# A change to a kernel

A Trainium2 kernel in raw Bass. Each change is traced through the code before it is run; then its result is given, and at the end why.

## The inputs

From the reference program:

~~~python
D_MODEL = 1024
BATCH = 1
SEQ = 512
DEPTH = 1
CHUNK = 64
N_PREV_CHUNKS = 8
BAND_CHUNKS = N_PREV_CHUNKS + 1
N_HEADS = 16
HEAD_DIM = 64
D_ATTN = N_HEADS * HEAD_DIM
D_CONV = D_MODEL
CONV_WIDTH = 3
MAX_REL = 256
D_FF = 4 * D_MODEL
N_BRANCHES = 2
EPS = 1e-6
NEG_INF = -1e30
DEPTH_2 = 2
F32 = jnp.float32
N_MIXERS = 4
GRID_W = 64
MEM_LEN = 256
NORM_EPS = 1e-6
ATT_HEADS = 16
ATT_KV_HEADS = 4
ATT_HEAD_DIM = D_MODEL // ATT_HEADS
ATT_Q_W = ATT_HEADS * ATT_HEAD_DIM
ATT_KV_W = ATT_KV_HEADS * ATT_HEAD_DIM
ROPE_THETA = 10000.0
WINDOW = 128
ATT_BLOCK = 128
NA_ROWS_MAX = 8
NA_COLS = 16
NA_QCOLS = 16
NA_KCOLS = NA_QCOLS + NA_COLS
X_HEADS = 4
X_HEAD_DIM = 128
X_W = X_HEADS * X_HEAD_DIM
HG_KEY_DIM = 128
HG_HEADS = D_MODEL // HG_KEY_DIM
HG_VAL_DIM = D_MODEL // HG_HEADS
HG_W = HG_HEADS * HG_KEY_DIM
HG_CHUNK = 16
SSM_INNER = 2 * D_MODEL
SSM_HEAD_DIM = 64
SSM_HEADS = SSM_INNER // SSM_HEAD_DIM
SSM_GROUPS = 8
SSM_HEADS_PER_GROUP = SSM_HEADS // SSM_GROUPS
def setup_inputs(seed=0):
    out = dict(first_inputs(seed))
    for name, value in second_inputs(seed + 1).items():
        if name != "x":
            out[name + "_2"] = value
    return out
def setup_inputs(seed=0):
    import zlib
    import numpy as np
    out = dict(_drawn_inputs(seed))
    spreads = {}
    factors = {'q_norm_g': 8.0,
     'k_norm_g': 8.0,
     'conv_b': 4.901,
     'b_gate': 8.0,
     'mem_norm_g_2': 4.602,
     'a_sink_2': 8.0,
     'b_lb_logits_2': 60.632,
     'ffn_conv_b_2': 4.283,
     'b_norm_g_2': 8.0}
    for name, (base, spread) in spreads.items():
        noise = np.random.default_rng([zlib.crc32(name.encode()), seed]).standard_normal(out[name].shape)
        drawn = base * np.exp(spread * noise) if base else spread * noise
        out[name] = jnp.asarray(drawn.astype(out[name].dtype))
    for name, factor in factors.items():
        out[name] = (out[name] * factor).astype(out[name].dtype)
    return out
~~~

## The kernel

This version passes the check below. Parts that the changes do not touch are left out, as marked.

~~~python
from contextlib import ExitStack, contextmanager
import numpy as np
import concourse.bass as bass
from concourse import mybir
F32 = mybir.dt.float32
F32R = mybir.dt.float32r
ALU = mybir.AluOpType
ACT = mybir.ActivationFunctionType
P = 128
T = 512
D = 1024
DT = D // P
BLOCKS = T // P
EPS = 1e-6
NEG = -1e30
RING = 4
SLOT_TILES = 8
BANKS = 4
HEADS, HEAD_DIM, CHUNK, MAX_REL = 16, 64, 64, 256
# ... lines 20 to 22 left out
MEM = 256
KV_HEADS = 4
X_HEADS = 4
FF2 = 2816 // P
HG_HEADS, HG_CHUNK = 8, 16
CHUNKS = T // HG_CHUNK
BLOCK_CHUNKS = P // HG_CHUNK
LEAD = {"qkv", "up0", "memkv", "a_in", "a_out", "ffn_in0", "b_in", "b_out", "ffn_in1"}
# ... lines 31 to 38 stand in the diff
_at = 0
for _name, _n in [
# ... lines 41 to 61 left out
class Stage:
    def __init__(self, name, cbs, kt, first_slot, first_cb, prev):
        self.name, self.cbs, self.kt = name, cbs, kt
        self.first_slot, self.first_cb, self.prev = first_slot, first_cb, prev
        self.slots = cbs * kt // SLOT_TILES
        self.lead = name in LEAD
        self.free = None
# ... lines 69 to 74 left out
    def bank(self, c):
        return (self.first_cb + c) % BANKS
class Order:
    def __init__(self, eng, own):
        self.eng, self.own, self.count, self.last = eng, own, {}, None
        self.it = self.lo = None
        self.per, self.base = {}, {}
    def wait(self):
        if self.last is not None:
            self.eng.wait_ge(*self.last)
    def __call__(self, ins, sem=None):
        sem = self.own if sem is None else sem
        ins.then_inc(sem, 1)
        self.count[sem] = self.count.get(sem, 0) + 1
        if self.it is None:
            self.last = (sem, self.count[sem])
        else:
            per = self.per[sem]
            self.last = (sem, self.it * per + (self.count[sem] - self.lo * per))
# ... lines 94 to 97 left out
        self.last = None
        before = dict(self.count)
# ... lines 100 to 112 left out
def column(buf, i):
    if isinstance(i, int):
        return buf[:, i:i + 1]
# ... lines 116 to 121 stand in the diff
        self.v, self.out_part, self.out_cols, self.last, self.dst = v, out_part, out_cols, last, dst
        self.heads_bias = heads_bias
def build(nc, stream, x_in, mem_in, consts_in, rope_in, params_in, masks_in, ext_in, out):
    stages = {}
    slot = cb = 0
    prev = None
    for name, cbs, kt in STAGES:
# ... lines 129 to 134 left out
    with ExitStack() as ctx:
        def sem(name):
            return ctx.enter_context(nc.semaphore(name))
        KB = 1024
        base = (nc.sbuf_base + 63) // 64 * 64
        def sb(name, shape, offset, dtype=F32):
            return nc.alloc_sbuf_tensor_at(name, [P] + list(shape), dtype, offset=base + offset)
# ... lines 142 to 145 left out
        h_hi = sb("h_hi", [DT, T], 64 * KB, F32R)
        h_lo = sb("h_lo", [DT, T], 80 * KB, F32R)
# ... lines 148 to 153 left out
        small = {}
# ... lines 155 to 165 left out
        rstd_in = sb("rstd_in", [T], at)
# ... lines 167 to 169 left out
        def ar(name, shape, kb, dtype=F32):
            return sb(name, shape, arena + int(kb * KB), dtype)
# ... lines 172 to 174 left out
        normed = ar("normed", [2, T], 76)
# ... lines 176 to 180 left out
        v_feat = ar("v_feat", [2, T], 64)
        toeplitz = ar("toeplitz", [2, T], 80)
        probs = ar("probs", [4, T], 84)
        probs_t = ar("probs_t", [2, T], 92)
# ... lines 185 to 191 left out
        mem = ar("mem", [DT, MEM], 80)
        mem_k = [ar(f"mem_k{i}", [X_HEADS, MEM], 80 + 8 * i) for i in range(2)]
        mem_v = [ar(f"mem_v{i}", [MEM // P, X_HEADS * P], 84 + 8 * i) for i in range(2)]
# ... lines 195 to 200 stand in the diff
        xq = ar("xq", [X_HEADS, T], 48)
        probs2 = ar("probs2", [4, T], 56)
        probs2_t = ar("probs2_t", [2, T], 64)
# ... lines 204 to 208 left out
        hg_in = [ar(f"hg_in{i}", [5, T], 24 + 10 * i) for i in range(2)]
# ... lines 210 to 218 left out
        rstd_head = ar("rstd_head", [T], 88)
# ... lines 220 to 223 left out
        def const(name, n=P):
            c = CONST_COLS[name]
            return consts[:, c:c + n]
        def param(name, i=0):
            c = PARAM_COLS[name]
            if isinstance(i, int):
                return params[:, c + i:c + i + 1]
            return params[:, bass.ds(i + c, 1)]
        acc = [ctx.enter_context(nc.psum_tensor(f"acc{i}", [P, T], F32)) for i in range(BANKS)]
        ps_s = [ctx.enter_context(nc.psum_tensor(f"ps_s{i}", [P, T], F32)) for i in range(2)]
        ps_t = ctx.enter_context(nc.psum_tensor("ps_t", [P, T], F32))
        ps_o = ctx.enter_context(nc.psum_tensor("ps_o", [P, T], F32))
        small_in = sem("small_in")
        mem_loaded = sem("mem_loaded")
        loaded = [sem(f"loaded{i}") for i in range(RING)]
        bias_in = [sem(f"bias_in{i}") for i in range(2)]
        hi_made = sem("hi_made")
        split_made = sem("split_made")
        slot_done = sem("slot_done")
        for s in stages.values():
            s.free = sem(f"free_{s.name}")
# ... lines 245 to 247 left out
        h_ready = sem("h_ready")
        o_ready = sem("o_ready")
# ... lines 250 to 259 left out
        v_ready = sem("v_ready")
# ... lines 261 to 294 left out
        units1, units_win, units_x = [], [], [[], []]
        for h in range(HEADS):
            off = HEAD_DIM * (h % 2)
            for t in range(BLOCKS):
                units1.append(Unit(
# ... lines 300 to 302 left out
                    out_part=off, out_cols=(t * P, (t + 1) * P), last=h % 2 == 1 and t == BLOCKS - 1,
                    dst=o_all[:, h // 2, :], heads_bias=(h, t == 0)))
            kv = 2 * (h // 8) + h % 2
            for t in range(BLOCKS):
                lo, hi = max(0, t - 1), min(BLOCKS, t + 2)
                m = CONST_COLS["win_mask"] + (lo - t + 1) * P
                units_win.append(Unit(
# ... lines 310 to 312 left out
                    out_part=off, out_cols=(t * P, (t + 1) * P), last=h % 2 == 1 and t == BLOCKS - 1,
                    dst=o2[:, h // 2, :]))
        for layer in range(2):
            for h in range(X_HEADS):
                for t in range(BLOCKS):
# ... lines 318 to 324 stand in the diff
            sp.dma_start(params[:], params_in).then_inc(small_in, 16)
            sp.dma_start(consts[:], consts_in).then_inc(small_in, 16)
# ... lines 327 to 331 left out
            with sp.Fori(1, n_slots // RING, 1) as it:
                for s in range(RING):
                    sp.wait_ge(split_made, it * RING + (s + 1 - RING))
# ... lines 335 to 340 left out
        def _(pool):
            def split(it, s):
                pool.wait_ge(loaded[s], it * 16 + 16)
                if not isinstance(it, int):
                    pool.wait_ge(slot_done, it * RING + (s + 1 - RING))
                raw = w_raw[:, s, :]
                hi = w_hi[:, s, :, :].rearrange("p t n -> p (t n)")
                lo = w_lo[:, s, :, :].rearrange("p t n -> p (t n)")
                nc.gpsimd.tensor_tensor(hi, raw, small["zero"][:].to_broadcast([P, D]), ALU.add).then_inc(hi_made, 1)
                pool.wait_ge(hi_made, it * RING + (s + 2))
                nc.gpsimd.tensor_tensor(lo, raw, f32(hi), ALU.subtract).then_inc(split_made, 1)
            nc.gpsimd.memset(small["zero"][:], 0.0).then_inc(hi_made, 1)
# ... lines 353 to 366 left out
        def _(pe):
# ... lines 368 to 373 left out
            def three_passes(st, ps, s, t, x_hi, x_lo, k, cols):
                hi, lo = w_hi[:, s, t, :], w_lo[:, s, t, :]
                nc.tensor.matmul(ps, hi, x_hi[:, k, 0:cols], start=(k == 0), stop=False)
                nc.tensor.matmul(ps, hi, x_lo[:, k, 0:cols], start=False, stop=False)
                mm = nc.tensor.matmul(ps, lo, x_hi[:, k, 0:cols], start=False, stop=(k == st.kt - 1))
                if t == SLOT_TILES - 1:
                    mm.then_inc(slot_done, 1)
            def bank_free(st, c):
                if isinstance(c, int) and c < BANKS:
                    if st.prev is not None:
                        pe.wait_ge(st.prev.free, st.prev.cbs - BANKS + c + 1)
                else:
                    pe.wait_ge(st.free, c - (BANKS - 1))
            def products(st, it, body, j, x_hi, x_lo, cols=T, ready=None):
                bank_free(st, it * body + j)
                for k in range(st.kt):
                    tile = j * st.kt + k
                    if tile % SLOT_TILES == 0:
                        pe.wait_ge(split_made, it * (body * st.kt // SLOT_TILES) + (st.first_slot + tile // SLOT_TILES + 1))
                    if ready is not None:
# ... lines 394 to 410 stand in the diff
                products(st, 0, st.cbs, c, x_hi, x_lo, cols, ready)
            def looped(st, body, x_hi, x_lo, ready=None, then=None):
                if st.lead:
                    lead(st, x_hi, x_lo, ready, then)
                else:
                    for j in range(body):
                        products(st, 0, body, j, x_hi, x_lo, T, ready if j == 0 else None)
                assert body % BANKS == 0 and body * st.kt // SLOT_TILES % RING == 0 and (body == BANKS or not st.lead)
                with pe.Fori(1, st.cbs // body, 1) as it:
                    for j in range(body):
                        products(st, it, body, j, x_hi, x_lo)
            def waits_for(sem_, first):
                return lambda k: pe.wait_ge(sem_, first + k + 1)
            def sum_square(i, tiles, ones, cols=T, sq=square):
                if i == 0:
                    n["rms"] += 1
                    take_t(rms_ready, n["rms"])
                pe.wait_ge(sq_ready, n["sq"] + 1)
# ... lines 429 to 439 stand in the diff
                pe.wait_ge(st.free, c + 1)
                for b in range(blocks):
                    mm = nc.tensor.transpose(ps_t[:, b * P:(b + 1) * P], src[:, b * P:(b + 1) * P], const("ident"))
                mm.then_inc(vt_done, 1)
            def rotate(st, i):
                take_t(rope_done, i + 1)
# ... lines 446 to 452 stand in the diff
                        return
                    u = units[i]
                    if u0 + i >= 2:
                        pe.wait_ge(s_used, u0 + i - 1)
                    nc.tensor.matmul(ps_s[(u0 + i) % 2][:, 0:u.width], u.q, u.k, start=True, stop=True).then_inc(s_ready, 1)
                def turn(i):
# ... lines 459 to 461 left out
                    src = p[:, (u0 + i) % 4, :]
# ... lines 463 to 465 left out
                def weigh(i):
# ... lines 467 to 476 left out
                    if u.last:
                        n["o"] += 1
# ... lines 479 to 493 stand in the diff
                block_at(st, c, h_hi, h_lo)
                for i in plan[c]:
                    sum_square(0, 1, const("pair_ones"))
                if c > 2 * DT:
                    transpose_v(st, c - 1, v_feat[:, (c - 1) % 2, :])
# ... lines 499 to 505 stand in the diff
            def proj(it):
                first = isinstance(it, int)
                for j in range(4):
                    if j % 2 == 0:
                        products(st, it, 4, j, o_hi1, o_lo1, ready=waits_for(o_ready, 0) if first and j == 0 else None)
                    else:
                        products(st, it, 4, j, y_hi, y_lo, ready=waits_for(y_ready, 0) if first and j == 1 else None)
            proj(0)
            with pe.Fori(1, st.cbs // 4, 1) as it:
                proj(it)
# ... lines 516 to 552 stand in the diff
                block_at(st, c, h_hi, h_lo)
                for i in plan[c]:
                    rotate(st, i)
                if 11 <= c <= 12:
# ... lines 557 to 575 stand in the diff
                def own(d, bank, at):
                    for b in range(BLOCKS):
# ... lines 578 to 580 left out
                def level(d, i, bank, at):
                    half = HG_CHUNK << i
# ... lines 583 to 614 left out
            def head_updates(h, d):
                bank = ps_s[1 - d]
                pe.wait_ge(v_ready, v0 + h + 1)
                pe.wait_ge(hg_s, 3 * h + 2 + d)
                pe.wait_ge(hg_ke, 2 * h + d + 1)
                for b in range(BLOCKS - 1):
                    src = b + d
# ... lines 622 to 624 left out
            def head_out(h):
                pe.wait_ge(hg_chain, h + 1)
                pe.wait_ge(o_taken, n["o"])
                for b in range(BLOCKS):
# ... lines 629 to 634 left out
                    for i, (left, right) in enumerate(parts):
                        mm = nc.tensor.matmul(ps_o[:, cols], left, right, start=(i == 0), stop=(i == len(parts) - 1))
# ... lines 637 to 644 stand in the diff
                    head_updates(h - 1, 1)
                head_in(h + 1, 1)
# ... lines 647 to 657 left out
                head_in(h + 1, 4)
# ... lines 659 to 667 stand in the diff
            n = {"sq": 0, "rms": 0, "unit": 0}
            def squared(src, cols=T, sq=square):
                bufs = sq.shape[1]
                if n["sq"] >= bufs:
                    act.wait_ge(sq_used, n["sq"] - bufs + 1)
                nc.scalar.activation(sq[:, n["sq"] % bufs, 0:cols], src, ACT.Square).then_inc(sq_ready, 1)
                n["sq"] += 1
            def root(sums, scale, eps, cols=T, dst=rms):
                act.wait_ge(sq_used, sums)
                if n["rms"]:
                    act.wait_ge(rms_used, n["rms"])
                nc.scalar.activation(dst[:, 0:cols], ps_t[:, 0:cols], ACT.Sqrt, scale=scale, bias=eps).then_inc(rms_ready, 1)
                n["rms"] += 1
            def norm(src, sem_, first, cols=T, sq=square):
                for i in range(DT):
# ... lines 683 to 689 stand in the diff
                        return
                    u, b = units[i], (u0 + i) % 4
                    act.wait_ge(s_used, u0 + i + 1)
                    nc.scalar.activation(p[:, b, 0:u.width], p[:, b, 0:u.width], ACT.Exp, scale=-1.0,
                                         bias=small["neg_max"][:, b:b + 1],
                                         accum_out=small["row_sum"][:, b:b + 1]).then_inc(p_ready, 1)
                    if u.sink is not None:
                        nc.scalar.activation(small["sink_exp"][:, b:b + 1], u.sink[0], ACT.Exp,
                                             bias=small["neg_max"][:, b:b + 1]).then_inc(sink_ready, 1)
                    if u.heads_bias is not None and i >= BLOCKS:
                        load_bias(i + BLOCKS)
                def take(i):
# ... lines 702 to 705 left out
                    nc.scalar.activation(p_t[:, b, 0:u.width], ps_t[:, 0:u.width], ACT.Copy).then_inc(pt_ready, 1)
                def load_bias(i):
# ... lines 708 to 710 left out
                    if h >= 2:
                        act.wait_ge(s_used, u0 + i - BLOCKS)
# ... lines 713 to 717 left out
                exps(1)
# ... lines 719 to 724 stand in the diff
            for i in range(DT):
                squared(x_res[:, i, :])
            root(DT, 1.0 / D, small["eps_d"][:])
            st = stages["qkv"]
            for c in range(2 * DT + 1):
                if c < 2 * DT:
                    act.wait_ge(st.free, c + 1)
                    squared(qk[:, c, :])
                if c:
# ... lines 734 to 764 stand in the diff
                if 0 <= h < HG_HEADS:
                    act.wait_ge(st.free, X_HEADS + 5 * h + j + 1)
                    t_ = hg_in[h % 2][:, j, :]
                    nc.scalar.activation(t_, t_, func).then_inc(done, 1)
            def head_in(h):
                for j in (2, 3):
                    head_act(h, j, ACT.Sigmoid, hg_sig)
                head_act(h, 0, ACT.Silu, hg_silu_q)
                head_act(h - 1, 4, ACT.Silu, hg_silu_g)
# ... lines 774 to 784 left out
            for h in range(HG_HEADS):
# ... lines 786 to 803 left out
                nc.scalar.activation(hg_v[:].rearrange("p b n -> p (b n)"), ps_t[:], ACT.Copy).then_inc(v_ready, 1)
# ... lines 805 to 816 left out
        def _(dve):
            step = Order(dve, dve_own)
            n = {"rms": 0, "v": 0, "unit": 0, "sink": 0, "vbuf": 0}
            def split(src, hi, lo, sem_, gain=None):
                step.wait()
                if gain is None:
                    step(nc.vector.tensor_copy(hi, src))
                    step.wait()
                    step(nc.vector.tensor_tensor(lo, src, f32(hi), ALU.subtract), sem_)
                else:
                    step(nc.vector.tensor_scalar(hi, src, gain, None, ALU.mult))
                    step.wait()
                    step(nc.vector.scalar_tensor_tensor(lo, src, gain, f32(hi), ALU.mult, ALU.subtract), sem_)
            def invert_rms(dst, src=rms, cols=T):
                n["rms"] += 1
# ... lines 832 to 839 stand in the diff
                for i in range(DT):
# ... lines 841 to 851 left out
            def scaled(st, c, dst, factor=None):
                cols = dst.shape[-1]
                dve.wait_ge(slot_done, st.made(c))
                step.wait()
                src, by = acc[st.bank(c)][:, 0:cols], rstd_in[:, 0:cols]
                if factor is None:
# ... lines 858 to 874 stand in the diff
                    dve.wait_ge(s_ready, u0 + i + 1)
# ... lines 876 to 905 left out
                top(0)
# ... lines 907 to 912 stand in the diff
                n["unit"] += len(units)
            for dst, value in [("eps_d", EPS), ("eps_q", HEAD_DIM * EPS), ("eps_v", EPS)]:
# ... lines 915 to 939 left out
            plan = lagged(st.cbs, BANKS, 2 * DT)
            for c in range(st.cbs):
# ... lines 942 to 948 stand in the diff
                    step(nc.vector.scalar_tensor_tensor(qk[:, i, :], qk[:, i, :], param("q_g") if i < DT else
                                                        small["k_g8"][:], rstd[:], ALU.mult, ALU.mult), qk_ready)
# ... lines 951 to 953 left out
            for d in range(2):
# ... lines 955 to 959 left out
                step.wait()
# ... lines 961 to 967 stand in the diff
                w = [param("conv_w", 8 * k + i) for k in range(3)]
                scaled(st, 3 * i, cg)
# ... lines 970 to 1005 left out
            for half in range(2):
                st = stages[f"up{half}"]
                for i in range(HALF):
# ... lines 1009 to 1011 left out
                    step(nc.vector.scalar_tensor_tensor(t_, acc[st.bank(i)][:], 0.0, rstd_in[:], ALU.max, ALU.mult), st.free)
# ... lines 1013 to 1034 stand in the diff
                def conv(i):
                    g, t_ = hid_tmp[:, i, :], ffn_tmp[:, i % 2, :]
# ... lines 1037 to 1045 left out
                def hidden(i):
                    up, t_ = hid_tmp[:, i, :], ffn_tmp[:, i % 2, :]
                    scaled(st, 2 * i + 1, up)
                    dve.wait_ge(gelu_ready, layer * FF2 + i + 1)
# ... lines 1050 to 1055 left out
                st = stages[f"ffn_out{layer}"]
                for i in range(DT):
# ... lines 1058 to 1069 stand in the diff
            plan = lagged(st.cbs, BANKS, 10)
            for c in range(st.cbs):
                if c < 10:
# ... lines 1073 to 1079 stand in the diff
                    dst = q_win[:, i, :] if i < DT else k_win[:, i - DT, :]
                    dve.wait_ge(rope_rot, i + 1)
# ... lines 1082 to 1084 left out
                    step(nc.vector.tensor_tensor(dst, dst, rope[:, 0, :], ALU.mult))
                    step.wait()
# ... lines 1087 to 1101 stand in the diff
            by_chunk = lambda ap: ap.rearrange("p (c t) -> p c t", t=HG_CHUNK)
            key, qd, grow, qb = (hg_key_f, hg_key_b), (hg_qd_f, hg_qd_b), (hg_grow_f, hg_grow_b), (hg_qb_f, hg_qb_b)
            small_of = lambda name, d: small[name + "_" + "fb"[d]]
            for t_ in [*hg_level_k, end_f, end_b]:
                step.wait()
# ... lines 1107 to 1115 stand in the diff
                    i = 8 * d + h
                    dve.wait_ge(hg_sig, 2 * h + d + 1)
# ... lines 1118 to 1186 left out
            def head_scores(h, part):
                dve.wait_ge(hg_st, 3 * h + part + 1)
                into = [hg_s_f, hg_s_b]
                def keep(d, level, bank, at, done=None):
# ... lines 1191 to 1197 left out
                    else:
                        half = HG_CHUNK << (level - 1)
                        spans = P // half // 2
                        dst = into[d][:].rearrange("p b (s x t) -> p b s x t", x=2, t=half)[:, :, :, 1 - d, :]
                        src = bank[:, at:at + T // 2].rearrange("p (b s t) -> p b s t", b=BLOCKS, t=half)
# ... lines 1203 to 1217 left out
            def head_states(h):
                for d, state in enumerate([hg_state_f, hg_state_b]):
# ... lines 1220 to 1222 left out
                    for i in range(BLOCKS - 1):
# ... lines 1224 to 1228 left out
                        else:
                            over = b + d
                            step(nc.vector.scalar_tensor_tensor(state[:, b, :], state[:, b + 2 * d - 1, :], blk[:, over:over + 1],
                                                                u_[:, b, :], ALU.mult, ALU.add), done)
# ... lines 1233 to 1245 stand in the diff
                head_queries(h)
                if h:
# ... lines 1248 to 1255 left out
                head_scores(h, 1)
                head_in(h + 1, 4)
# ... lines 1258 to 1263 stand in the diff
    k, n = w.shape
    return w.reshape(k // P, P, n // P, P).transpose(2, 0, 1, 3).reshape(-1, P, P)
# ... lines 1266 to 1271 left out
def shape_constants():
# ... lines 1273 to 1275 left out
    half = HEAD_DIM // 2
# ... lines 1277 to 1296 left out
def layout(a):
# ... lines 1298 to 1301 left out
    win = blocks["w_in"]
    conv = [win[24 + 8 * part + i] for i in range(DT) for part in (1, 2, 0)]
# ... lines 1304 to 1310 stand in the diff
    b_in = [b_in[40 + i] for i in range(X_HEADS)] + [b_in[8 * part + h] for h in range(HG_HEADS) for part in range(5)]
    def ffn_in(layer):
        return weight_tiles(a["ffn_w_in_2"][layer]).reshape(2, FF2, DT, P, P).transpose(1, 0, 2, 3, 4)
# ... lines 1314 to 1322 stand in the diff
        if name in LEAD:
            lead = tiles[at:at + BANKS * kt]
# ... lines 1325 to 1348 left out
~~~

## The check

Each version is built for the chip and then run in the instruction-level simulator with its race detector on. The run must end, and the outputs must be finite and agree with the reference within bounds. A version can fail by a data race, a semaphore race, a deadlock, NaN or inf, wrong values, a read of memory that it has not written, or a refusal by the build. The simulator fills memory that was never written with NaN and refuses most reads of bytes that still belong to an earlier tile.

## Change 1, to the kernel above

~~~diff
--- before.py
+++ after.py
@@ -31,8 +31,7 @@
 STAGES = [
     ("qkv", 24, 8), ("conv", 24, 8), ("gate", 16, 8), ("proj", 16, 8), ("out", 8, 8),
     ("up0", HALF, 8), ("down0", 8, HALF), ("up1", HALF, 8), ("down1", 8, HALF),
-    ("memkv", 16, 8),
-    ("a_in", 16, 8), ("a_out", 8, 12), ("ffn_in0", 2 * FF2, 8), ("ffn_out0", 8, FF2),
+    ("a_in", 16, 8), ("memkv", 16, 8), ("a_out", 8, 12), ("ffn_in0", 2 * FF2, 8), ("ffn_out0", 8, FF2),
     ("b_in", 44, 8), ("b_out", 8, 12), ("ffn_in1", 2 * FF2, 8), ("ffn_out1", 8, FF2),
 ]
 PARAM_COLS = {}
@@ -116,6 +115,12 @@
     return buf[:, bass.ds(i, 1)]
 def f32(ap):
     return ap.bitcast(F32)
+class Joined:
+    def __init__(self, first, tiles, second):
+        self.first, self.tiles, self.second = first, tiles, second
+    def __getitem__(self, index):
+        _, k, cols = index
+        return self.first[:, k, cols] if k < self.tiles else self.second[:, k - self.tiles, cols]
 class Unit:
     def __init__(self, q, k, width, bias, scale, sink, v, out_part, out_cols, last, dst, heads_bias=None):
         self.q, self.k, self.width, self.bias, self.scale, self.sink = q, k, width, bias, scale, sink
@@ -195,6 +200,7 @@
         o2 = ar("o2", [12, T], 0)
         o_lo2 = ar("o_lo2", [12, T], 0, F32R)
         o_hi2 = ar("o_hi2", [12, T], 24, F32R)
+        o_hi3 = Joined(ar("o_hi_x", [X_HEADS, T], 24, F32R), X_HEADS, sb("o_hi_heads", [HG_HEADS, T], 80 * KB, F32R))
         q_win = ar("q_win", [DT, T], 24)
         k_win = ar("k_win", [2, T], 40)
         v_win = ar("v_win", [BLOCKS, KV_HEADS * HEAD_DIM], 44)
@@ -318,7 +324,12 @@
                     units_x[layer].append(Unit(
                         q=xq[:, h, t * P:(t + 1) * P], k=mem_k[layer][:, h, :], width=MEM, bias=small["zero"][:].to_broadcast([P, MEM]),
                         scale=float(P) ** -0.5, sink=None, v=[mem_v[layer][:, b, h * P:(h + 1) * P] for b in range(MEM // P)],
-                        out_part=0, out_cols=(t * P, (t + 1) * P), last=t == BLOCKS - 1, dst=o2[:, DT + h, :]))
+                        out_part=0, out_cols=(t * P, (t + 1) * P), last=t == BLOCKS - 1,
+                        dst=o2[:, h + (0 if layer else DT), :]))
+        MEM_SUMS, MEM_LEAD = 2, 4
+        mem_turn = lambda c: MEM_LEAD + DT + 1 + 3 * (c - BANKS)
+        A_OUT_TURNS = [2, 3, 4, 5, 6, 7, 8, 9, 10, 12, 15]
+        B_IN_TURNS = [1, 4, 7, 10, 13]
         block = ctx.enter_context(nc.Block())
         @block.sync
         def _(sp):
@@ -394,17 +405,19 @@
                         ready(k)
                     three_passes(st, acc[st.bank(j)][:, 0:cols], (st.first_slot + tile // SLOT_TILES) % RING,
                                  tile % SLOT_TILES, x_hi, x_lo, k, cols)
-            def lead(st, x_hi, x_lo, ready, then=None, cols=T):
+            def lead_step(st, k, x_hi, x_lo, cols=T):
+                for c in range(BANKS):
+                    tile = k * BANKS + c
+                    if k == 0:
+                        bank_free(st, c)
+                    if tile % SLOT_TILES == 0:
+                        pe.wait_ge(split_made, st.first_slot + tile // SLOT_TILES + 1)
+                    three_passes(st, acc[st.bank(c)][:, 0:cols], (st.first_slot + tile // SLOT_TILES) % RING,
+                                 tile % SLOT_TILES, x_hi, x_lo, k, cols)
+            def lead(st, x_hi, x_lo, ready, then=None):
                 for k in range(st.kt):
                     ready(k)
-                    for c in range(BANKS):
-                        tile = k * BANKS + c
-                        if k == 0:
-                            bank_free(st, c)
-                        if tile % SLOT_TILES == 0:
-                            pe.wait_ge(split_made, st.first_slot + tile // SLOT_TILES + 1)
-                        three_passes(st, acc[st.bank(c)][:, 0:cols], (st.first_slot + tile // SLOT_TILES) % RING,
-                                     tile % SLOT_TILES, x_hi, x_lo, k, cols)
+                    lead_step(st, k, x_hi, x_lo)
                     if then is not None:
                         then(k)
             def block_at(st, c, x_hi, x_lo, ready=None, cols=T):
@@ -429,11 +442,9 @@
                 nc.tensor.matmul(ps_t[:, 0:cols], ones, sq[:, n["sq"] % sq.shape[1], 0:cols],
                                  start=(i == 0), stop=(i == tiles - 1)).then_inc(sq_used, 1)
                 n["sq"] += 1
-            def input_norm(cols=T):
-                def then(k):
-                    for i in [k] if k < 5 else range(5, DT) if k == 5 else []:
-                        sum_square(i, DT, const("ones"), cols)
-                return then
+            def input_norm(k):
+                for i in [k] if k < 5 else range(5, DT) if k == 5 else []:
+                    sum_square(i, DT, const("ones"))
             def transpose_v(st, c, src, blocks=BLOCKS):
                 n["v"] += 1
                 take_t(v_ready, n["v"])
@@ -446,7 +457,7 @@
                 pe.wait_ge(st.free, i + 1)
                 src = q_win[:, i, :] if i < DT else k_win[:, i - DT, :]
                 nc.tensor.matmul(ps_t[:], const("rot"), src, start=True, stop=True).then_inc(rope_rot, 1)
-            def attention(units, p, p_t):
+            def attention(units, p, p_t, also):
                 u0 = n["unit"]
                 def scores(i):
                     if i >= len(units):
@@ -479,15 +490,17 @@
                 for i in range(3):
                     scores(i)
                 for i in range(len(units)):
+                    scores(i + 3)
                     turn(i)
-                    scores(i + 3)
                     if i:
                         weigh(i - 1)
+                    for work in also.get(i, []):
+                        work()
                 weigh(len(units) - 1)
                 n["unit"] += len(units)
             st = stages["qkv"]
             pe.wait_ge(small_in, 80)
-            lead(st, h_hi, h_lo, waits_for(h_ready, 0), input_norm())
+            lead(st, h_hi, h_lo, waits_for(h_ready, 0), input_norm)
             n["h"] += DT
             plan = lagged(st.cbs, BANKS, 2 * DT)
             for c in range(BANKS, st.cbs):
@@ -499,7 +512,7 @@
             transpose_v(st, st.cbs - 1, v_feat[:, (st.cbs - 1) % 2, :])
             pe.wait_ge(v_ready, n["v"])
             pe.wait_ge(qk_ready, 2 * DT)
-            attention(units1, probs, probs_t)
+            attention(units1, probs, probs_t, {})
             looped(stages["conv"], 12, h_hi, h_lo)
             looped(stages["gate"], 4, h_hi, h_lo)
             st = stages["proj"]
@@ -516,37 +529,27 @@
             looped(stages["out"], 4, h_hi, h_lo, ready=waits_for(m_ready, 0))
             for half in range(2):
                 looped(stages[f"up{half}"], 4, h_hi, h_lo, ready=waits_for(h_ready, n["h"]),
-                       then=input_norm() if half == 0 else None)
+                       then=input_norm if half == 0 else None)
                 looped(stages[f"down{half}"], 4, u_hi, u_lo, ready=waits_for(u_ready, half * HALF))
             n["h"] += DT
-            st = stages["memkv"]
-            lead(st, h_hi, h_lo, waits_for(h_ready, n["h"]), input_norm(MEM), MEM)
-            n["h"] += DT
-            for c in range(BANKS, st.cbs):
-                block_at(st, c, h_hi, h_lo, cols=MEM)
-                if (c - 1) % 8 >= 4:
-                    transpose_v(st, c - 1, v_feat[:, (c - 1) % 2, :], MEM // P)
-            transpose_v(st, st.cbs - 1, v_feat[:, (st.cbs - 1) % 2, :], MEM // P)
             def post_norm(st, c, sq):
                 for i in lagged(st.cbs, BANKS if st.lead else 1, DT).get(c, []):
                     sum_square(i, DT, const("ones"), sq=sq)
             def conv_mlp(layer):
-                looped(stages[f"ffn_in{layer}"], 4, h_hi, h_lo, ready=waits_for(h_ready, n["h"]), then=input_norm())
+                looped(stages[f"ffn_in{layer}"], 4, h_hi, h_lo, ready=waits_for(h_ready, n["h"]), then=input_norm)
                 n["h"] += DT
                 st = stages[f"ffn_out{layer}"]
                 for c in range(st.cbs):
                     block_at(st, c, hid_hi, hid_lo, waits_for(hid_ready, layer * FF2) if c == 0 else None)
                     post_norm(st, c, ffn_tmp)
                 post_norm(st, st.cbs, ffn_tmp)
-            def mixer_out(layer):
-                st = stages["ab"[layer] + "_out"]
-                lead(st, o_hi2, o_lo2, waits_for(o_ready, DT + 12 * layer))
+            def mixer_out(st, x_hi):
                 for c in range(BANKS, st.cbs):
-                    block_at(st, c, o_hi2, o_lo2)
+                    block_at(st, c, x_hi, o_lo2)
                     post_norm(st, c, square)
                 post_norm(st, st.cbs, square)
             st = stages["a_in"]
-            lead(st, h_hi, h_lo, waits_for(h_ready, n["h"]), input_norm())
+            lead(st, h_hi, h_lo, waits_for(h_ready, n["h"]), input_norm)
             n["h"] += DT
             plan = lagged(st.cbs, BANKS, 10)
             for c in range(BANKS, st.cbs):
@@ -557,19 +560,54 @@
                     transpose_v(st, c - 1, v_feat[:, (c - 1) % 2, :])
             pe.wait_ge(v_ready, n["v"])
             pe.wait_ge(rope_ready, 10)
-            attention(units_win, probs2, probs2_t)
+            mem_st = stages["memkv"]
+            def mem_sums():
+                for i in range(DT):
+                    sum_square(i, DT, const("ones"), MEM)
+            def mem_lead(k):
+                pe.wait_ge(h_ready, n["h"] + k + 1)
+                lead_step(mem_st, k, h_hi, h_lo, MEM)
+            def mem_block(c):
+                if (c - 1) % 8 >= 4:
+                    transpose_v(mem_st, c - 1, normed[:, (c - 1) % 2, :], MEM // P)
+                if c < mem_st.cbs:
+                    block_at(mem_st, c, h_hi, h_lo, cols=MEM)
+            also = {MEM_SUMS: [mem_sums]}
+            for k in range(DT):
+                also[MEM_LEAD + k] = [lambda k=k: mem_lead(k)]
+            for c in range(BANKS, mem_st.cbs + 1):
+                also[mem_turn(c)] = [lambda c=c: mem_block(c)]
+            attention(units_win, probs2, probs2_t, also)
+            n["h"] += DT
             pe.wait_ge(st.free, st.cbs)
-            attention(units_x[0], probs2, probs2_t)
-            mixer_out(0)
+            pe.wait_ge(mem_st.free, mem_st.cbs)
+            pe.wait_ge(v_ready, n["v"])
+            st = stages["a_out"]
+            def out_lead(k):
+                pe.wait_ge(o_ready, DT + k + 1)
+                lead_step(st, k, o_hi2, o_lo2)
+            also = {}
+            for k, turn_ in enumerate(A_OUT_TURNS):
+                also[turn_] = [lambda k=k: out_lead(k)]
+            attention(units_x[0], probs2, probs2_t, also)
+            for k in range(len(A_OUT_TURNS), st.kt):
+                out_lead(k)
+            mixer_out(st, o_hi2)
             conv_mlp(0)
             st = stages["b_in"]
-            lead(st, h_hi, h_lo, waits_for(h_ready, n["h"]), input_norm())
+            lead(st, h_hi, h_lo, waits_for(h_ready, n["h"]), input_norm)
             n["h"] += DT
             pe.wait_ge(st.free, X_HEADS)
-            attention(units_x[1], probs2, probs2_t)
             def head_in(h, j):
                 if h < HG_HEADS:
                     block_at(st, X_HEADS + 5 * h + j, h_hi, h_lo)
+                else:
+                    out_lead(2 * j)
+                    out_lead(2 * j + 1)
+            def out_lead(k):
+                pe.wait_ge(o_ready, DT + 12 + k + 1)
+                lead_step(stages["b_out"], k, o_hi3, o_lo2)
+            attention(units_x[1], probs2, probs2_t, {B_IN_TURNS[j]: [lambda j=j: head_in(0, j)] for j in range(5)})
             def head_scores(h, part):
                 pe.wait_ge(hg_k, h + 1)
                 qd, key, rest = (hg_qd_f, hg_qd_b), (hg_grow_f, hg_grow_b), hg_in[h % 2][:, 2:4, :]
@@ -637,8 +675,6 @@
                 mm.then_inc(hg_o, 1)
                 n["o"] += 1
             v0 = n["v"]
-            for j in range(5):
-                head_in(0, j)
             for h in range(HG_HEADS):
                 head_in(h + 1, 0)
                 if h:
@@ -659,9 +695,11 @@
                 head_scores(h, 2)
                 head_updates(h, 0)
             head_updates(HG_HEADS - 1, 1)
+            out_lead(10)
             head_out(HG_HEADS - 1)
             sum_square(0, 1, const("ones"), sq=ffn_tmp[:, 0:1, :])
-            mixer_out(1)
+            out_lead(11)
+            mixer_out(stages["b_out"], o_hi3)
             conv_mlp(1)
         @block.scalar
         def _(act):
@@ -683,7 +721,7 @@
                     act.wait_ge(sem_, first + i + 1)
                     squared(src[:, i, 0:cols], cols, sq)
                 root(n["sq"], 1.0 / D, small["eps_d"][:], cols)
-            def attention(units, p, p_t):
+            def attention(units, p, p_t, also):
                 u0 = n["unit"]
                 def exps(i):
                     if i >= len(units):
@@ -719,6 +757,8 @@
                 for i in range(len(units)):
                     take(i)
                     exps(i + 2)
+                    if i in also:
+                        also[i]()
                 n["unit"] += len(units)
             act.wait_ge(small_in, 80)
             act.wait_ge(setup_done, 1)
@@ -734,31 +774,32 @@
                     root(DT + c, 1.0, small["eps_q"][:])
             act.wait_ge(setup_done, 2)
             nc.scalar.activation(small["lb_exp"][:], small["lb_exp"][:], ACT.Exp).then_inc(setup_act, 1)
-            attention(units1, probs, probs_t)
+            attention(units1, probs, probs_t, {})
             for c in range(2 * DT):
                 act.wait_ge(stages["gate"].free, c + 1)
                 nc.scalar.activation(gates[:, c, :], gates[:, c, :], ACT.Tanh, scale=0.5,
                                      bias=small["half_gate_b"][:, c:c + 1]).then_inc(gate_ready, 1)
             norm(x_res, stages["out"].free, 0)
             act.dma_start(mem[:], mem_in).then_inc(mem_loaded, 16)
-            act.wait_ge(mem_loaded, 16)
-            for i in range(DT):
-                squared(mem[:, i, :], MEM)
-            root(n["sq"], 1.0 / D, small["eps_d"][:], MEM)
             def gelus(layer):
                 for i in range(FF2):
                     act.wait_ge(conv_ready, layer * FF2 + i + 1)
                     t_ = ffn_tmp[:, i % 2, :]
                     nc.scalar.activation(t_, t_, ACT.Gelu_apprx_tanh).then_inc(gelu_ready, 1)
             norm(x_res, stages["down1"].free, 0)
-            attention(units_win, probs2, probs2_t)
-            attention(units_x[0], probs2, probs2_t)
+            def mem_norm():
+                act.wait_ge(mem_loaded, 16)
+                for i in range(DT):
+                    squared(mem[:, i, :], MEM)
+                root(n["sq"], 1.0 / D, small["eps_d"][:], MEM)
+            attention(units_win, probs2, probs2_t, {MEM_SUMS: mem_norm})
+            attention(units_x[0], probs2, probs2_t, {})
             norm(y_all, stages["a_out"].free, 0)
             norm(x_res, x_ready, 0)
             gelus(0)
             norm(y_all, stages["ffn_out0"].free, 0, sq=ffn_tmp)
             norm(x_res, x_ready, DT)
-            attention(units_x[1], probs2, probs2_t)
+            attention(units_x[1], probs2, probs2_t, {})
             st = stages["b_in"]
             v0 = DT + 8 + 2
             def head_act(h, j, func, done):
@@ -832,8 +873,8 @@
                 dve.wait_ge(rms_ready, n["rms"])
                 step.wait()
                 step(nc.vector.reciprocal(dst[:, 0:cols], src[:, 0:cols]), rms_used)
-            def layer_input(src, gain, cols=T):
-                for i in range(DT):
+            def layer_input(src, gain, cols=T, tiles=range(DT)):
+                for i in tiles:
                     split(src[:, i, 0:cols], h_hi[:, i, 0:cols], h_lo[:, i, 0:cols], h_ready, gain(i))
             def add_norm(gain, next_gain=None):
                 invert_rms(rstd)
@@ -858,17 +899,17 @@
                     step(nc.vector.tensor_tensor(dst, src, by, ALU.mult), st.free)
                 else:
                     step(nc.vector.scalar_tensor_tensor(dst, src, factor, by, ALU.mult, ALU.mult), st.free)
-            def feat_v(st, c, cols=T):
+            def feat_v(st, c, buf, cols=T):
                 if n["v"] >= 1:
                     dve.wait_ge(vt_done, n["v"])
-                scaled(st, c, v_feat[:, c % 2, 0:cols])
+                scaled(st, c, buf[:, c % 2, 0:cols])
             def tok_v(dst):
                 n["v"] += 1
                 dve.wait_ge(vt_done, n["v"])
                 step.wait()
                 blocks = dst.shape[1]
                 step(nc.vector.tensor_copy(dst, ps_t[:, 0:blocks * P].rearrange("p (b n) -> p b n", n=P)), v_ready)
-            def attention(units, p):
+            def attention(units, p, also):
                 u0 = n["unit"]
                 def top(i):
                     u, b = units[i], (u0 + i) % 4
@@ -907,6 +948,8 @@
                 top(1)
                 for i in range(len(units)):
                     scale(i)
+                    for work in also.get(i, []):
+                        work()
                     if i:
                         out_of(i - 1)
                 out_of(len(units) - 1)
@@ -942,7 +985,7 @@
                 if c < 2 * DT:
                     scaled(st, c, qk[:, c, :])
                 else:
-                    feat_v(st, c)
+                    feat_v(st, c, v_feat)
                 for i in plan.get(c, []):
                     invert_rms(rstd)
                     step.wait()
@@ -961,7 +1004,7 @@
                 step(nc.vector.tensor_tensor(low, ex(d, 1), one, ALU.mult))
                 step.wait()
                 step(nc.vector.tensor_scalar(one, low, -1.0, 1.0, ALU.mult, ALU.add))
-            attention(units1, probs)
+            attention(units1, probs, {})
             st = stages["conv"]
             cg, u, t_ = conv_tmp[:, 0, :], conv_tmp[:, 1, :], conv_tmp[:, 2, :]
             for i in range(DT):
@@ -1013,22 +1056,11 @@
                     step.wait()
                     step(nc.vector.tensor_tensor(t_, t_, t_, ALU.mult))
                     split(t_, u_hi[:, i, :], u_lo[:, i, :], u_ready)
-                if half == 1:
-                    dve.wait_ge(mem_loaded, 16)
-                    layer_input(mem, lambda i: param("mem_g", i), MEM)
                 st = stages[f"down{half}"]
                 for i in range(DT):
                     dve.wait_ge(slot_done, st.made(i))
                     step.wait()
                     step(nc.vector.tensor_tensor(x_res[:, i, :], acc[st.bank(i)][:], x_res[:, i, :], ALU.add), st.free)
-            invert_rms(rstd_in, cols=MEM)
-            st = stages["memkv"]
-            for layer in range(2):
-                for j in range(4):
-                    scaled(st, 8 * layer + j, mem_k[layer][:, j, :])
-                for j in range(4):
-                    feat_v(st, 8 * layer + 4 + j, MEM)
-                    tok_v(mem_v[layer][:, :, j * P:(j + 1) * P])
             def conv_mlp(layer, next_gain):
                 invert_rms(rstd_in)
                 st = stages[f"ffn_in{layer}"]
@@ -1058,12 +1090,12 @@
                     take(st, i, y_all[:, i, :])
                 add_norm(lambda i: param("norm_g", 32 * layer + 24 + i), next_gain)
             def mixer_out(layer):
-                for i in range(12):
-                    split(o2[:, i, :], o_hi2[:, i, :], o_lo2[:, i, :], o_ready)
                 st = stages["ab"[layer] + "_out"]
                 for i in range(DT):
                     take(st, i, y_all[:, i, :])
                 add_norm(lambda i: param("norm_g", 32 * layer + 8 + i), lambda i: param("norm_g", 32 * layer + 16 + i))
+            def split_out(i, o_hi):
+                split(o2[:, i, :], o_hi[:, i, 0:T], o_lo2[:, i, :], o_ready)
             layer_input(x_res, lambda i: param("norm_g", i))
             invert_rms(rstd_in)
             st = stages["a_in"]
@@ -1073,7 +1105,7 @@
                     scaled(st, c, q_win[:, c, :] if c < DT else k_win[:, c - DT, :],
                            float(HEAD_DIM) ** -0.5 if c < DT else None)
                 elif c < 12:
-                    feat_v(st, c)
+                    feat_v(st, c, v_feat)
                 else:
                     scaled(st, c, xq[:, c - 12, :])
                 for i in plan.get(c, []):
@@ -1087,15 +1119,46 @@
                     step(nc.vector.tensor_tensor(dst, dst, normed[:, 0, :], ALU.add), rope_ready)
                 if 10 <= c < 12:
                     tok_v(v_win[:, :, (c - 10) * P:(c - 9) * P])
-            attention(units_win, probs2)
-            attention(units_x[0], probs2)
+            mem_st = stages["memkv"]
+            def mem_block(c):
+                layer, j = divmod(c, 8)
+                if j < 4:
+                    scaled(mem_st, c, mem_k[layer][:, j, :])
+                else:
+                    feat_v(mem_st, c, normed, MEM)
+            def mem_tokens(c):
+                layer, j = divmod(c, 8)
+                if j >= 4:
+                    tok_v(mem_v[layer][:, :, (j - 4) * P:(j - 3) * P])
+            also = {i: [] for i in range(len(units_win))}
+            also[0].append(lambda: dve.wait_ge(mem_loaded, 16))
+            for i in range(DT):
+                also[i // 2].append(lambda i=i: layer_input(mem, lambda i: param("mem_g", i), MEM, [i]))
+            also[MEM_SUMS].append(lambda: invert_rms(rstd_in, cols=MEM))
+            for c in range(mem_st.cbs):
+                if c >= BANKS:
+                    also[mem_turn(c + 1)].append(lambda c=c: mem_tokens(c))
+            for c in range(mem_st.cbs):
+                also[mem_turn(max(c, BANKS)) + (2 if c >= BANKS else 0)].append(lambda c=c: mem_block(c))
+            attention(units_win, probs2, also)
+            also = {i: [lambda i=i: split_out(i, o_hi2)] for i in range(DT)}
+            for j in range(X_HEADS - 1):
+                also.setdefault(4 * j + 5, []).append(lambda j=j: split_out(DT + j, o_hi2))
+            attention(units_x[0], probs2, also)
+            split_out(DT + X_HEADS - 1, o_hi2)
             mixer_out(0)
             conv_mlp(0, lambda i: param("norm_g", 32 + i))
             invert_rms(rstd_in)
             st = stages["b_in"]
             for j in range(X_HEADS):
                 scaled(st, j, xq[:, j, :])
-            attention(units_x[1], probs2)
+            def head_in(h, j):
+                if h < HG_HEADS:
+                    scaled(st, X_HEADS + 5 * h + j, hg_in[h % 2][:, j, :])
+                else:
+                    for i in [range(0, 4), range(4, 7), range(7, 9), range(9, 11), ()][j]:
+                        split_out(i, o_hi3)
+            attention(units_x[1], probs2, {B_IN_TURNS[j] + 2: [lambda j=j: head_in(0, j)] for j in range(5)})
             for s_ in (hg_s_f, hg_s_b):
                 step.wait()
                 step(nc.vector.memset(s_[:], 0.0))
@@ -1107,9 +1170,6 @@
                 step(nc.vector.memset(t_[:], 0.0))
             def near_of(d, side, level):
                 return (near_f, near_b)[d][:, (3 * side + level) * CHUNKS:(3 * side + level + 1) * CHUNKS]
-            def head_in(h, j):
-                if h < HG_HEADS:
-                    scaled(st, X_HEADS + 5 * h + j, hg_in[h % 2][:, j, :])
             def head_decays(h):
                 for d in range(2):
                     f_ = hg_in[h % 2][:, 2 + d, :]
@@ -1233,13 +1293,11 @@
             def head_out(h):
                 invert_rms(rstd_head, ffn_tmp[:, 1, :])
                 step.wait()
-                step(nc.vector.scalar_tensor_tensor(o2[:, h, :], ps_o[:], param("b_norm_g", h), rstd_head[:], ALU.mult, ALU.mult),
+                step(nc.vector.scalar_tensor_tensor(o2[:, X_HEADS + h, :], ps_o[:], param("b_norm_g", h), rstd_head[:], ALU.mult, ALU.mult),
                      o_taken)
                 dve.wait_ge(hg_silu_g, h + 1)
                 step.wait()
-                step(nc.vector.tensor_tensor(o2[:, h, :], o2[:, h, :], hg_in[h % 2][:, 4, :], ALU.mult))
-            for j in range(5):
-                head_in(0, j)
+                step(nc.vector.tensor_tensor(o2[:, X_HEADS + h, :], o2[:, X_HEADS + h, :], hg_in[h % 2][:, 4, :], ALU.mult))
             for h in range(HG_HEADS):
                 head_decays(h)
                 head_in(h + 1, 0)
@@ -1258,6 +1316,7 @@
                 head_scores(h, 2)
             head_states(HG_HEADS - 1)
             head_out(HG_HEADS - 1)
+            split_out(X_HEADS + HG_HEADS - 1, o_hi3)
             mixer_out(1)
             conv_mlp(1, None)
 def weight_tiles(w):
@@ -1304,7 +1363,7 @@
     proj = [blocks[w][i] for i in range(DT) for w in ("w_attn_proj", "w_conv_proj")]
     perm = [4 * (2 * (s // 8) + s % 2) + (s % 8) // 2 for s in range(HEADS)]
     cols = np.concatenate([np.arange(h * HEAD_DIM, (h + 1) * HEAD_DIM) for h in perm])
-    a_in, a_out = a["a_w_in_2"][0], a["a_w_out_2"][0]
+    a_in, a_out, b_out = a["a_w_in_2"][0], a["a_w_out_2"][0], a["b_w_out_2"][0]
     a_in = np.concatenate([a_in[:, cols], a_in[:, D:]], 1)
     a_out = np.concatenate([a_out[cols], a_out[D:]], 0)
     b_in = weight_tiles(a["b_w_in_2"][0]).reshape(-1, DT, P, P)
@@ -1314,9 +1373,8 @@
     up, down = blocks["w_up"], blocks["w_down"]
     order = [win[:24], conv, blocks["w_gate"], proj, blocks["w_out"],
              up[:HALF], down[:, :HALF], up[HALF:], down[:, HALF:],
-             weight_tiles(a["w_mem_kv_2"][0]), weight_tiles(a["w_mem_kv_2"][1]),
-             weight_tiles(a_in), weight_tiles(a_out), ffn_in(0), weight_tiles(a["ffn_w_out_2"][0]),
-             b_in, weight_tiles(a["b_w_out_2"][0]), ffn_in(1), weight_tiles(a["ffn_w_out_2"][1])]
+             weight_tiles(a_in), weight_tiles(a["w_mem_kv_2"][0]), weight_tiles(a["w_mem_kv_2"][1]), weight_tiles(a_out), ffn_in(0), weight_tiles(a["ffn_w_out_2"][0]),
+             b_in, weight_tiles(np.concatenate([b_out[D:], b_out[:D]], 0)), ffn_in(1), weight_tiles(a["ffn_w_out_2"][1])]
     tiles = np.concatenate([np.asarray(o).reshape(-1, P, P) for o in order])
     at = 0
     for name, cbs, kt in STAGES:
~~~

### Trace

1. Hunks in order.
- `STAGES`: `a_in` now precedes `memkv`.
- `Joined`, `o_hi3`: 4 tiles at arena 24 KB plus 8 tiles at base 80 KB.
- `units_x[1]` outputs go to `o2[:, h]`; turn constants are added.
- PE: `lead` is split into `lead_step`; `input_norm` loses an argument; `attention` takes `also` and issues `scores(i+3)` before `turn(i)`; memkv, part of a_out and part of b_in run inside attention; part of b_out runs inside head 7.
- ACT: `mem_norm` moves to turn 2 of `units_win`.
- DVE: mem splits, `mem_block`, `mem_tokens`, `split_out` and `head_in(0, j)` move into attention; `head_in(8, j)` splits b_out inputs; `feat_v` takes a buffer; heads write `o2[:, X_HEADS + h]`.
- Host: weight order, b_out rows rotated.

2. Host order. `order` has a_in, the two mem arrays (16 column blocks), then a_out, matching `STAGES`. `np.concatenate([b_out[D:], b_out[:D]], 0)` puts the cross-attention rows first. Layer 1 has cross heads in `o2` tiles 0..3 and HG heads in 4..11. They agree.

3. Scores moved earlier. `scores(i+3)` waits `s_used >= u0+i+2`, the release of score i+1. At i=0 that is 2, given by `top(0)` and `top(1)`. For a middle turn, DVE must reach `top(i+1)` without waiting for `turn(i)`. The later `top` calls are in left-out lines. ACT's `exps(i+2)` needs them also, so a call inside `scale(i)` is consistent with the printed loops; the exact line is unseen. The bank `(u0+i+3)%2` is that of score i+1, so the wait guards the right bank.

4. Mem splits overwriting h. DVE writes `h_hi[:, i, 0:256]` at turns 0..3. Could a_in still read h? DVE's a_in loop ran all 16 `scaled` or `feat_v` calls, each with `dve.wait_ge(slot_done, st.made(c))`, before attention. That closes it. `mem_lead(k)` at turn 4+k waits `n["h"] + k + 1`; `n["h"]` grows only after attention, so k=0 waits for the first mem tile and k=7 (turn 11) for the eighth.

5. Mem sums at turn 2. PE runs scores(5), turn(2), weigh(1), eight sums. ACT runs take(2), exps(4), eight squares, root. DVE runs scale(2), then `invert_rms`. Is there a cycle? PE's weigh(1) needs at most out_of(0), which DVE issued at turn 1. Root waits `sq_used`, the sums wait `sq_ready`, and `take_t(rms_ready, ...)` guards `ps_t`. turn(3) then waits for the root. No cycle shows, on the placement of `top` from step 3.

6. Mem blocks. `mem_turn(4)` = 4+8+1 = 13, `mem_turn(5)` = 16, `mem_turn(16)` = 49; there are 64 units, so every key is in range. At turn 13 DVE empties blocks 0..3 while PE's block 4 waits `free >= 1`; both reach it without the other's later turn. DVE reads block 4 at turn 15. PE at 16 transposes tile 4 after `free >= 5`, and DVE's `tok_v` at 16 takes it. Block 5 is emptied at 18. Last: DVE block 15 at 48, PE transpose at 49, tokens at 49. `(c-1) % 8 >= 4` gives tiles 4..7 and 12..15, matching `j >= 4`.

7. Bytes. `mem` is 80..88 KB of the arena; `mem_k[0]` 80..84 and `mem_v[0]` 84..88 overwrite it. First overwrite is turn 13; ACT's reads ended before `rms_ready`, awaited at turn 2, and DVE's own reads ended at turn 3. `mem` now lives through down1 and a_in. The old version held mem_k and mem_v over 80..96 during a_in, so a_in had no buffer of its own there. `normed` is 76..80, clear of `probs2` (56..64) and `probs2_t` (64..68); `v_feat` at 64..68 would have collided, and the new argument avoids that.

8. a_out inputs. `o_hi2` is 24..48, over q_win, k_win and v_win. DVE's last out_of of `units_win` comes after PE's last weigh, and TensorE matmuls complete in program order, so those reads have ended. Tile 8+j has its final out_of at turn 4j+4 and its split at 4j+5: 5, 9, 13, then after the loop.

9. Order of `o_ready`. Turn 5 runs split 5, then split 8; turn 6 runs split 6. So the count DT+7 arrives with tile 6 unsplit. `out_lead(6)` runs at `A_OUT_TURNS[6]` = 8, after turn(8). Softmax sums are per query partition and the transpose moves queries to columns, so normalisation by `scale(8)` must precede turn(8), and DVE split tile 6 two turns earlier. Likewise tile 7 (split 7, used 9), tile 8 (5, 10), tile 9 (9, 12), tile 10 (13, 15). The count alone would not protect tile 6; the turn does. The exact wait in turn is left out.

10. b_in in cross attention. PE blocks 4..8 run at turns 1, 4, 7, 10, 13; DVE reads at 3, 6, 9, 12, 15, inside 16 units. Block 8 needs `free >= 5`, given at turn 3. `hg_in[0]` is 24..34, clear of xq (48..56).

11. b_out in head 7. `o_hi_heads` covers h_lo. The last h_lo reader is b_in block 43, `head_in(7, 4)`, which DVE awaited through `slot_done` in head 6. PE takes tiles 2j, 2j+1 while DVE has supplied 4, 7, 9, 11 tiles after j=0..3; each wait DT+12+k+1 is met in order. Tile 11 follows `head_out(7)`, which PE issues before `out_lead(11)`. Banks: b_in.free is 44 by then.

12. `o_hi_x` is 24..32, slots 0..3 of `hg_in[0]`, head 6's buffer; slot 4 (32..34), the gate that head_out(6) still needs, is spared. Could PE still read slots 2 and 3 (`rest`)? DVE writes them at j=0 without a `slot_done` wait. Before that it passed head_scores(6, 2), which waits `hg_st >= 21`. If every `rest` read precedes that increment, the write is ordered; those lines are left out. Tile 10 also needs head_out(6) before j=3, again unseen.

13. Layer 1 outputs. DVE takes all eight b_out blocks before `add_norm` rewrites h_lo, so `o_hi_heads` is not overwritten under a matmul. `Joined` receives integer k at each use.

14. Weighing. No printed line produces a fault. The riskiest new access is `split_out(2..3, o_hi3)` over `hg_in[0]`; the `hg_st` wait is the line that appears to close it. Next is the out-of-order `o_ready` count, covered by the turn distance. The forecast is a pass, with the hidden head lines as the remaining doubt.

Verdict before the run: it passes the check (chance of passing: 77 in 100).

### Result

The version passed the check.

## Why change 1 passed

A near version read memory that it had not written, or went out of bounds:

~~~text
RuntimeError: Attempt to read data for sbuf tensor o2_104 (id: 61) accessed memory that's potentially conflicting with
  - hid_hi_116 (line 146, 
~~~

From that version to this one:

~~~diff
--- before.py
+++ after.py
@@ -1294,9 +1294,9 @@
                 invert_rms(rstd_head, ffn_tmp[:, 1, :])
                 step.wait()
-                step(nc.vector.scalar_tensor_tensor(o2[:, h, :], ps_o[:], param("b_norm_g", h), rstd_head[:], ALU.mult, ALU.mult),
+                step(nc.vector.scalar_tensor_tensor(o2[:, X_HEADS + h, :], ps_o[:], param("b_norm_g", h), rstd_head[:], ALU.mult, ALU.mult),
                      o_taken)
                 dve.wait_ge(hg_silu_g, h + 1)
                 step.wait()
-                step(nc.vector.tensor_tensor(o2[:, h, :], o2[:, h, :], hg_in[h % 2][:, 4, :], ALU.mult))
+                step(nc.vector.tensor_tensor(o2[:, X_HEADS + h, :], o2[:, X_HEADS + h, :], hg_in[h % 2][:, 4, :], ALU.mult))
             for h in range(HG_HEADS):
                 head_decays(h)
~~~

The change moves layer 1's cross-attention results to the front of `o2`: `dst=o2[:, h + (0 if layer else DT), :]` gives tiles 0 to 3. The eight heads therefore have to fill tiles 4 to 11, which `o2[:, X_HEADS + h, :]` does in both statements of `head_out`. `split_out(i, o_hi3)` then reads all twelve tiles, and `np.concatenate([b_out[D:], b_out[:D]], 0)` orders the weight rows to match.

The near version kept `o2[:, h, :]`. Its heads wrote tiles 0 to 7, so heads 0 to 3 replaced the cross results, and nothing in layer 1 wrote tiles 8 to 11. Tile 7 was also split at j = 2 of head 7, before `head_out(HG_HEADS - 1)`. The message reports a read of `o2_104` over bytes of `hid_hi_116`, the hidden activations of the MLP between the layers. The tile is not named; it is likely one of the last six. The rule, that most reads of bytes still held by another tensor are refused, comes from the check and the message.

With the offset, `range(7, 9)` reads heads 3 and 4, `range(9, 11)` reads heads 5 and 6, and tile 11 is split after `head_out(HG_HEADS - 1)`.

The trace in hindsight. The forecast was right. Step 2 decided it: "cross heads in `o2` tiles 0..3 and HG heads in 4..11", matched to the rotated rows. It did not ask what tiles 8 to 11 would hold under the old index, and step 14 ranked another access as riskiest. Steps 11 and 12 came closer by tying tiles 10 and 11 to `head_out(6)` and `head_out(7)`.



Steps 3, 9 and 12 rested on left-out lines: the place of `top`, the wait inside `turn`, the `rest` reads and the place of `head_out(6)`. The pass settles these for the simulator: no race was reported on `hg_in[0]`, and tile 6 was split before use despite the early `o_ready` count. Chip timing was not run.

To carry over. When a change renumbers the tiles of a shared buffer, list for each tile its writer in that layer and check that this write comes before the tile's read, and that the weight rows follow the same order.
